# A change to a kernel

A Trainium2 kernel in raw Bass for eight cores. Each change is traced through the code before it is run; then its result is given, and at the end why.

## The inputs

From the reference program:

~~~python
D_MODEL = 1024
BATCH = 32
SEQ = 256
DEPTH = 1
DEC_BATCH = 4
DEC_SEQ = 2048
PAST_LEN = 512
GRID_W = 64
N_HEADS = 8
HEAD_DIM = 64
D_ATT = N_HEADS * HEAD_DIM
N_POOL_GROUPS = 4
POOL_WINDOWS = (2, 4, 8, 16)
D_POOL = 512
POOL_GROUP_DIM = D_POOL // N_POOL_GROUPS
N_BRANCHES = 2
D_IN = D_POOL + 3 * D_ATT + N_BRANCHES * D_MODEL
D_FF = 2816
NA_KH = 8
NA_KW = 16
Q_BLOCK = 128
N_MOD = 9
EPS = 1e-6
NEG = -1e30
kernel_name = "hybrid_pool_natten_macaron_step"
def setup_inputs(seed: int = 0) -> dict:
    key = jax.random.key(seed)
    ks = jax.random.split(key, 32)
    f32 = jnp.float32
    def nrm(k, shape, scale=1.0):
        return jax.random.normal(k, shape, f32) * scale
    def gain(k, shape):
        return 1.0 + 0.1 * jax.random.normal(k, shape, f32)
    D = D_MODEL
    return {
        "x_prompt": nrm(ks[0], (BATCH, SEQ, D)),
        "x_sample": nrm(ks[1], (DEC_BATCH, DEC_SEQ, D)),
        "cache_k": nrm(ks[2], (DEC_BATCH, DEPTH, PAST_LEN, N_HEADS, HEAD_DIM)),
        "cache_v": nrm(ks[3], (DEC_BATCH, DEPTH, PAST_LEN, N_HEADS, HEAD_DIM)),
        "c": nrm(ks[4], (DEC_BATCH, D)),
        "c_ctx": nrm(ks[5], (D,)),
        "w_ada": nrm(ks[6], (DEPTH, D, N_MOD * D), D ** -0.5),
        "b_ada": nrm(ks[7], (DEPTH, N_MOD * D), 0.02),
        "g_ff1": gain(ks[8], (DEPTH, D)),
        "w_ff1_in": nrm(ks[9], (DEPTH, D, 2 * D_FF), D ** -0.5),
        "w_ff1_out": nrm(ks[10], (DEPTH, D_FF, D), D_FF ** -0.5),
        "g_mix": gain(ks[11], (DEPTH, D)),
        "w_in": nrm(ks[12], (DEPTH, D, D_IN), D ** -0.5),
        "q_gain": gain(ks[13], (DEPTH, HEAD_DIM)),
        "k_gain": gain(ks[14], (DEPTH, HEAD_DIM)),
        "w_pool": nrm(ks[15], (DEPTH, N_POOL_GROUPS, POOL_GROUP_DIM, POOL_GROUP_DIM), POOL_GROUP_DIM ** -0.5),
        "pool_scale": gain(ks[16], (DEPTH, D_POOL)),
        "rpb": nrm(ks[17], (DEPTH, N_HEADS, 2 * NA_KH - 1, 2 * NA_KW - 1), 0.1),
        "w_br_pool": nrm(ks[18], (DEPTH, D_POOL, D), D_POOL ** -0.5),
        "w_br_att": nrm(ks[19], (DEPTH, D_ATT, D), D_ATT ** -0.5),
        "w_out": nrm(ks[20], (DEPTH, D, D), D ** -0.5),
        "g_ff2": gain(ks[21], (DEPTH, D)),
        "w_ff2_in": nrm(ks[22], (DEPTH, D, 2 * D_FF), D ** -0.5),
        "w_ff2_out": nrm(ks[23], (DEPTH, D_FF, D), D_FF ** -0.5),
    }
~~~

## The kernel

This version passes the check below. Parts that the changes do not touch are left out, as marked.

~~~python
import contextlib
import numpy as np
import concourse.bass as bass
import concourse.mybir as mybir
from concourse.bass_utils import run_bass_kernel_spmd
F32 = mybir.dt.float32
BF16 = mybir.dt.bfloat16
AF = mybir.ActivationFunctionType
ALU = mybir.AluOpType
D = 1024
DFF = 2816
NJ = DFF // 128
NBLK = NJ // 2
# ... lines 14 to 55 left out
    for which in range(2):
# ... lines 57 to 86 left out
def weave(main, total_main, side, total_side):
    m = s = 0.0
    alive = True
    for cost in main:
        m += cost
        while alive and s * total_main < m * total_side:
            try:
                s += next(side)
            except StopIteration:
                alive = False
    for _ in side:
        pass
def weave_gen(main, total_main, side, total_side):
    m = s = 0.0
    alive = True
    for cost in main:
        m += cost
        yield cost
        while alive and s * total_main < m * total_side:
            try:
                c = next(side)
# ... lines 108 to 112 left out
    for c in side:
# ... lines 114 to 121 left out
class Order:
    def __init__(self):
        self.steps = []
        self.nth = {}
        self.kinds = {}
# ... lines 127 to 134 left out
    def put(self, *step, bank=None):
        assert step not in self.nth, step
        self.nth[step] = self.kinds.get(step[0], 0)
        self.kinds[step[0]] = self.nth[step] + 1
# ... lines 139 to 143 left out
    def total(self, kind):
        return self.kinds[kind]
    def weight_sequence(self):
# ... lines 147 to 150 left out
        def win(half, nm):
            for u in range(2):
                seq.append((("win", half, nm, u), UIDX[("win", WCOL[nm] + u)]))
        def merge(half, jps):
            for jp in jps:
                seq.append((("g0", half, jp), UIDX[("win", 8 + jp)]))
                seq.append((("br", half, jp), UIDX[("br", jp)]))
                seq.append((("g1", half, jp), UIDX[("win", 12 + jp)]))
        def wo(half):
            for mu in range(4):
                seq.append((("wo", half, mu), UIDX[("wo", mu)]))
        ada = 12
        for b in range(NBLK):
            if b == 0:
                ff(0, b, ("ffg", "ffu"))
                seq += [(("ada", u), UIDX[("ada", u)]) for u in range(8, 12)]
                ff(0, b, ("ffd",))
            else:
                ff(0, b, ("ffg", "ffu", "ffd"))
                for _ in range(3):
                    if ada < 36:
                        seq.append((("ada", ada), UIDX[("ada", ada)]))
                        ada += 1
        for nm in ("q", "k", "p", "v"):
            win(0, nm)
        for nm in ("q", "k", "v"):
            win(1, nm)
        merge(0, [0])
        win(1, "p")
        merge(0, [1, 2, 3])
        merge(1, [0])
        wo(0)
        merge(1, [1, 2, 3])
        wo(1)
        for b in range(NBLK):
            ff(1, b, ("ffg", "ffu", "ffd"))
        return seq
    def load(self):
        while self.loaded < len(self.wseq) and self.free:
            slot = self.free.pop(0)
            self.slot.append(slot)
            self.uses[slot].append(self.loaded)
            self.put("wload", self.loaded)
            self.loaded += 1
    def landed(self, u):
        return self.uses[self.slot[u]].index(u) + 1
    def before(self, u):
        k = self.landed(u) - 1
        return self.uses[self.slot[u]][k - 1] if k else None
    def give_back(self, *tag):
        self.free.append(self.slot[self.wpos[tag]])
        self.load()
def norm_order(o, nm, stat_banks, gap=0):
    i = nm.i
    for c in range(8):
        o.put("sq", i, c)
        yield 1
    for _ in range(gap):
        yield 1
    o.put("stat", i, bank=stat_banks.next())
    for _ in range(gap - 1):
        yield 1
    o.put("rstd", i)
    yield 1
    for c in range(8):
        o.put("sc", i, c)
        if gap:
            yield 1
            if c:
                o.put("mod", i, c - 1)
        else:
            o.put("mod", i, c)
            yield 1
    if gap:
        yield 1
        o.put("mod", i, 7)
def ada_order(o, us, bank):
    for u in us:
        o.put("ada", u, bank=bank)
        o.give_back("ada", u)
# ... lines 231 to 239 stand in the diff
            try:
                next(side[0][1])
                k -= 1
            except StopIteration:
                side.pop(0)
    ntt = len(tiles)
    items = ff_items(which, ntt)
# ... lines 247 to 253 stand in the diff
            t = 2 if b == 1 else step + 1
            side.append((t, norm_order(o, NORMS[t], rings["B"], gap=4)))
        riders = []
# ... lines 257 to 262 stand in the diff
            o.put(*gu, bank=(rings["A"].next(), rings["A"].next()))
            if riders:
                o.put(*o.rider[gu], bank=rings["DN"].next())
                if jj == 1:
                    o.give_back("ada", riders[jj][0])
        if cur:
            gate_up(0)
            pump(3)
            if first and step == 0:
                run_all(norm_order(o, NORMS[1], rings["B"]))
            if first and step == 1:
                gate_up(1)
                bank = rings["C"].next()
                ada_order(o, range(8, 12), bank)
                o.put("adaev", 8, 4, bank=bank)
                o.put("der", 2)
        for m in range(8):
            if m == 4 and cur and not (first and step == 1):
                gate_up(1)
                pump(2)
            if prev:
# ... lines 284 to 290 stand in the diff
        if prev and which == 0 and prev[0] == NBLK - 1:
            t = tiles[prev[1]]
            if t < 4:
                o.put("spill", t)
            side.append((prev[1], norm_order(o, NORMS[5 + t], rings["B"], gap=4)))
        if prev and prev[1] == ntt - 1:
# ... lines 297 to 303 stand in the diff
    return side
def qk_order(o, half, nm, dense, stat):
    tiles = HALF_TILES[half] + ((4,) if half == 1 and nm == "k" else ())
    late = []
    for t in tiles:
        for hp in range(4):
            o.put("qk", half, nm, t, hp, bank=dense.next())
            late.append((half, nm, t, hp))
            if len(late) > 1:
                o.put("qkn", *late.pop(0), bank=stat.next())
            yield 2.0 * TT_ALL[t][1] / 512
    for u in range(2):
        o.give_back("win", half, nm, u)
    for x in late:
        o.put("qkn", *x, bank=stat.next())
def v_order(o, half, dense):
    o.put("vones", half)
    for i in range(NKV[half] // 128):
        o.put("v", half, i, bank=dense.next())
        yield 1.75
    for u in range(2):
        o.give_back("win", half, "v", u)
def pool_mix_order(o, half, g, dense):
    for ti in range(2):
        o.put("pmix", half, g, ti, bank=dense.next())
def p_order(o, half, dense, keep):
    late = []
    for g in range(4):
        if half == 0 and g == 0:
            o.put("ppad")
        if half == 1:
            o.put("phalo", g, bank=dense.next())
            yield 0.5
        for ti in range(2):
            o.put("p", half, g, ti, bank=dense.next())
            yield 1.75
        if g % 2 == 1:
            o.give_back("win", half, "p", g // 2)
        o.put("psum", half, g, 0)
        yield 0.25
        for x in late:
            pool_mix_order(o, half, x, dense)
        late = []
        for lvl in range(1, g + 1):
            o.put("psum", half, g, lvl)
            yield 0.25
        o.put("pedge", half, g)
        yield 0.25
        o.put("pdiff", half, g)
        yield 0.25
        if not keep:
            late.append(g)
    yield 0.25
    yield 0.25
    for x in late:
        pool_mix_order(o, half, x, dense)
def ctx_order(o):
    for n in range(16):
        o.put("cs", n)
        o.put("cexp", n)
        yield 1
        if n >= 1:
            o.put("cpv", n - 1)
        if n >= 2:
            o.put("cturn", n - 2)
        yield 1
    o.put("cturn", 14)
    o.put("cpv", 15)
    o.put("cturn", 15)
EBENTS = []
for _hp in range(4):
    for _b, _bs in EBTYPES:
        EBENTS.append((_hp, _b, _bs, sum(len(QTILES[e[1]]) * 256 for e in EBENTS), len(QTILES[_b]) * 256))
LATS = [(e, hp, b) for e, (hp, _tb, bs, _o, _w) in enumerate(EBENTS) for b in bs]
NLAT = len(LATS)
def lat_order(o):
    o.put("ebload", 0)
    o.put("ebload", 1)
    o.put("ebexp", 0)
    o.put("ebload", 2)
# ... lines 384 to 424 left out
def make_order():
# ... lines 426 to 433 left out
    o.put("stat", 0, bank=rings["B"].next())
# ... lines 435 to 437 left out
    o.put("rstd", 0)
# ... lines 439 to 446 left out
    while left and left[0][0] <= 2:
# ... lines 448 to 492 left out
SIGNALS = (
    "ld_cond ld_bada ld_gn ld_gains ld_cst ld_wpool ld_ident ld_vc ld_kct "
    "consts condb qg "
    "sq_a sq_p sq_v stat ln rstd sc_v sc_p xn_a xn_v "
# ... lines 497 to 503 left out
def build_program():
# ... lines 505 to 527 left out
    after, total, BANK = o.after, o.total, o.bank
    with es:
# ... lines 530 to 710 left out
        def tile_ready(q, i, c):
# ... lines 712 to 714 left out
            elif stage == 1:
                q.wait_ge(sig["up"], after("gu", 0, NBLK - 1, t, 1))
                q.wait_ge(sig["y"], after("dn", 0, NBLK - 1, t, c))
# ... lines 718 to 720 left out
        def scale_ready(q, i, c):
# ... lines 722 to 725 left out
            q.wait_ge(sig["rstd"], i + 1)
        block = es.enter_context(nc.Block())
        @block.tensor
        def tensor_program(e):
# ... lines 730 to 766 left out
            def stat(i):
                t = NORMS[i].tile
                n = TT_ALL[t][1]
                b = BANK["stat", i]
                take_bank(b, sig["ln"], after("rstd", i))
# ... lines 772 to 775 left out
                mm.then_inc(sig["stat"], 1)
# ... lines 777 to 972 left out
            do = dict(ada=ada, stat=stat, gu=gu, dn=dn, qk=qk, qkn=qkn, v=v, phalo=phalo, p=p, pmix=pmix, cs=cs,
# ... lines 974 to 978 left out
        def scalar_program(e):
# ... lines 980 to 988 left out
            def rstd(i):
# ... lines 990 to 995 left out
                q.wait_ge(sig["stat"], i + 1)
                e.activation(out=r, in_=bank_ap(BANK["stat", i])[:, 0:n], func=AF.Ln, bias=EPSC,
                             scale=1.0).then_inc(sig["ln"], 1)
                q.wait_ge(sig["ln"], i + 1)
                e.activation(out=r, in_=r, func=AF.Exp, scale=-0.5).then_inc(sig["rstd"], 1)
# ... lines 1001 to 1085 left out
            do = dict(sq=sq, rstd=rstd, mod=mod, gu=gu, qk=qk, qkn=qkn, v=v, pmix=pmix, cexp=cexp, ebexp=ebexp,
# ... lines 1087 to 1091 left out
        def vector_program(e):
# ... lines 1093 to 1239 left out
            def psum(half, g, lvl):
# ... lines 1241 to 1249 left out
                if lvl == 1:
                    q.wait_ge(sig["dn"], after("dn", 0, NBLK - 1, 4, 7))
# ... lines 1252 to 1426 left out
        def sync_program(e):
# ... lines 1428 to 1443 left out
            def spill(t):
                q.wait_ge(sig["y"], after("dn", 0, NBLK - 1, t, 7))
# ... lines 1446 to 1485 left out
            def out(t, m):
                t0, n, _c = TT_ALL[t]
                q.wait_ge(sig["y"], after("dn", 1, NBLK - 1, t, m))
# ... lines 1489 to 1633 left out
~~~

## The check

Each version is built for the chip and then run in the instruction-level simulator with its race detector on. The run must end, and the outputs must be finite and agree with the reference within bounds. A version can fail by a data race, a semaphore race, a deadlock, NaN or inf, wrong values, a read of memory that it has not written, or a refusal by the build. The simulator fills memory that was never written with NaN and refuses most reads of bytes that still belong to an earlier tile.

## Change 1, to the kernel above

~~~diff
--- before.py
+++ after.py
@@ -231,9 +231,8 @@
 def ff_items(which, ntt):
     if which == 0:
         begin = [(0, 0), (0, 1), (1, 0), (1, 1)] + [(b, t) for t in range(2, ntt) for b in (0, 1)]
-        end = [(b, t) for t in range(ntt) for b in (NBLK - 2, NBLK - 1)]
-        return begin + [(b, t) for b in range(2, NBLK - 2) for t in range(ntt)] + end
-    return [(b, t) for t in range(ntt) for b in (0, 1)] + [(b, t) for b in range(2, NBLK) for t in range(ntt)]
+        return begin + [(b, t) for b in range(2, NBLK) for t in range(ntt)]
+    return [(b, t) for b in range(NBLK) for t in range(ntt)]
 def ff_order(o, which, tiles, rings, side):
     def pump(k):
         while k > 0 and side:
@@ -247,7 +246,7 @@
     prev = None
     for cur in items + [None]:
         b, step = cur if cur else (NBLK, 0)
-        first, last = which == 0 and b == 0, b >= NBLK - 2
+        first, last = which == 0 and b == 0, b >= NBLK - 1
         while side and side[0][0] <= step and b == 0:
             pump(1)
         if which == 0 and cur in ((1, 1), (0, 2), (0, 3)):
@@ -257,6 +256,8 @@
         if which == 0 and 0 < b < 9 and 1 <= step <= 3:
             riders = [(12 + 3 * (b - 1) + step - 1, bb) for bb in range(2)]
         def gate_up(jj):
+            while side and o.kinds["stat"] > o.kinds["rstd"]:
+                pump(1)
             gu = ("gu", which, b, tiles[step], jj)
             if riders:
                 o.rider[gu] = ("adap",) + riders[jj]
@@ -284,7 +285,7 @@
                 o.put("dn", which, prev[0], tiles[prev[1]], m, bank=rings["DN"].next())
                 if which == 1 and prev[0] == NBLK - 1:
                     o.put("out", tiles[prev[1]], m)
-                pump(3 if last else 2)
+                pump(3 if last else 1 if b < 2 and cur != (1, 1) else 2)
         if cur and step == ntt - 1:
             o.give_back("ffg", which, b)
             o.give_back("ffu", which, b)
@@ -297,7 +298,7 @@
             o.give_back("ffd", which, prev[0])
             if which == 0 and prev[0] == 0:
                 o.put("mixconst")
-            if which == 0 and prev[0] == 8:
+            if which == 0 and prev[0] == 9:
                 for i in range(3, 9):
                     o.put("der", i)
         prev = cur
~~~

### Trace

1. The diff, in order.
 - `ff_items`: for `which == 0` the tail pairing of blocks `NBLK-2` and `NBLK-1` is dropped. For `which == 1` the head pairing of blocks 0 and 1 is dropped.
 - `last` becomes `b >= NBLK - 1`, which alters only the pump rate.
 - `gate_up` gains a loop that pumps `side` while more `stat` than `rstd` steps have been put. It touches order only, with bank ring B behind it.
 - The pump after each `dn` becomes 1 for `b < 2` except at `(1, 1)`.
 - `der` 3..8 moves from the end of block 8 to the end of block 9.
 No shape, access pattern, SBUF allocation or engine instruction body changes.

2. The item lists. `NJ = 22`, `NBLK = 11`. The wait `after("dn", 0, NBLK - 1, 4, 7)` names tile 4, so the first feed-forward has five tiles.
 - New list for `which == 0`: (0,0),(0,1),(1,0),(1,1),(0,2),(1,2),(0,3),(1,3),(0,4),(1,4), then (2,0)..(10,4). That is 10 + 45 = 55 = 11·5 items, each once. The assertion in `put` against a repeated step is met.
 - For `which == 1` it is plainly block-major.

3. Are the weights resident in time? `weight_sequence` gives `ffg, ffu, ffd` block by block, and `give_back` fires when `step == ntt - 1`.
 - The old tail held blocks 9 and 10 together through five tiles; the new one finishes 9 first. In `which == 1`, blocks 0 and 1 are likewise no longer held together.
 - The `which == 0` head, where two blocks and adas overlap, is unchanged.
 - Slots return in the same block sequence, no later relative to use than before. Demand on slots falls, so no new slot cycle appears.

4. Riders and `der`. With `0 < b < 9`, `step` 1..3, units are 12 + 3(b-1) + step - 1: b=1 gives 12..14 and b=8 gives 33..35, matching the 24 units after 12.
 - All are put by (8,3). `der` now goes out at `cur = (10,0)`, where `prev = (9,4)`.
 - Could a consumer come first? The mix norms are `NORMS[5 + t]`, appended when `prev[0] == 10`, first at `cur = (10,1)`. Their `mod` steps follow `der` on the order list.
 - `der 2`, put at `first and step == 1`, is untouched.
 The later `der` therefore still precedes the printed norms that need it.

5. The new loop in `gate_up`. Are the keys present? `o.put("stat", 0, ...)` and `o.put("rstd", 0)` run in `make_order`, ahead of the feed-forward items as printed; both keys exist.
 - Does it end? `pump(1)` drives `side[0][1]`, and on `StopIteration` pops it. A generator stopped between `stat` and `rstd` reaches `rstd` in at most three more yields. If `side` empties, the loop ends.
 - Only `side[0]` is part-run, so a second pending `stat` cannot hide behind it.
 Extra pumps only pull a norm's steps forward in one common list.

6. Does norm order still match the counters? The scalar program waits `sig["stat"], i + 1` and `sig["ln"], i + 1`, so norms must be put with i ascending. `side` is FIFO: at (1,1) t=2, at (0,2) t=3, at (0,3) t=4, and later 5 + t in tile order. `run_all(norm_order(o, NORMS[1], ...))` stands at (0,0), before any of these appends. The counters hold.

7. Slower pumping: can a tile's `gu` precede its normalised input?
 - A gapped norm yields 8 + 4 + 3 + 1 + 8 + 1 = 25 times. At (1,1) the rate stays 2, but NORMS[2] is appended at that item, giving 3 + 2 + 16 = 21 pumps; four yields remain.
 - At (0,2) the line `while side and side[0][0] <= step and b == 0: pump(1)` drains the rest before `gate_up(0)`.
 - NORMS[3] is appended at (0,2): 13 pumps there and 13 at (1,2), and (0,3) drains any remainder. NORMS[4] likewise before (0,4).
 - In `which == 1` every first visit to a tile has `b == 0`, so the same line acts on entries keyed by step.
 Lower rates cannot starve a gate matmul.

8. The end of `which == 0`, where less pumping occurs per tile. NORMS[5] is appended after (10,1) and gets 3 + 2 + 24 = 29 pumps at (10,2): complete. NORMS[6] completes at (10,3), NORMS[7] at (10,4).
 - NORMS[8] is appended after (10,4). The `None` item has no `gate_up`, so 24 pumps: it stops after `sc` 7, with `mod` 6 and 7 still due. NORMS[9] follows unstarted.
 - Formerly NORMS[8] was finished by then, so `left` had only key 4. Now it holds keys 3 and 4.
 - `while left and left[0][0] <= 2` leaves both for later lines, which are left out. A threshold of 2 allows for tiles 3 and 4 remaining, and FIFO order keeps NORMS[8] ahead. How they are woven before half 1 uses tile 3 is not printed.

9. Overwriting the normalised tile while `gu` reads it. `tile_ready` stage 1 waits `sig["up"], after("gu", 0, NBLK - 1, t, 1)` and `sig["y"], after("dn", 0, NBLK - 1, t, c)`. In the new list (10,t) is still the last item on tile t, so these still name the last reader and writer. `spill` and `out` use the same last block. `psum` waits for `dn` of (10,4), the last of all.

10. Hidden buffers between gate and down stages: their indexing is left out. The transitions now used, (b,t) to (b,t+1) and (b,4) to (b+1,0), already occurred in blocks 2..8, and the new tail has no other kind. A tile's two accumulations move further apart.

11. PSUM. Ring draws remain in list order, and `take_bank(b, sig["ln"], after("rstd", i))` records the release by looked-up count. The Trainium skill says engines must be kept off one bank and quadrant by semaphore; these waits come from the new order, not fixed numbers.

12. Weighing. No printed line yields a race, a missing producer or a cycle. The riskiest new access is NORMS[8]'s late `mod` 6 and 7 into tile 3 beyond the feed-forward; the printed `tile_ready` waits close its overwrite side, while its reader's placement rests on unseen lines. The forecast is that the check will pass, with a late norm or hidden buffer indexing as the remaining risk.

Verdict before the run: it passes the check (chance of passing: 77 in 100).

### Result

The version passed the check. It also gave the right result on a Trainium2 chip.

## Why change 1 passed

A near version deadlocked:

~~~text
DeadlockException: Deadlock detected!
simulate(): machine quiescent with 5 timeline(s) still parked — deadlock:
  Core 0: PE waits for ACT, ACT waits for PE.
  Core 0: PE is stuck at I-800 (EventSemaphore, just before kernel.py:746): s_ln (Sem116) is 4 and must be >= 5. ACT I-10952 (Activation, kernel.py:996) would add 1, but comes 3 instructions after I-10949, where ACT is stuck; 9 more instructions would add to it.
  Core 0: ACT is stuck at I-10949 (EventSemaphore, just before kernel.py:1017): s_gate (Sem126) is 14 and must be >= 15. PE I-815 (Matmult, kernel.py:739) would add 1, but comes 15 instructions after I-800, where PE is stuck; 183 more instructions would add to it.
[cut]
~~~

From that version to this one:

~~~diff
--- before.py
+++ after.py
@@ -257,4 +257,6 @@
             riders = [(12 + 3 * (b - 1) + step - 1, bb) for bb in range(2)]
         def gate_up(jj):
+            while side and o.kinds["stat"] > o.kinds["rstd"]:
+                pump(1)
             gu = ("gu", which, b, tiles[step], jj)
             if riders:
~~~

The place to break is the gap between a norm's `stat` and its `rstd`. The order list puts `stat`, then with `gap=4` three bare yields, then `rstd`. A `gu` put inside that gap stands ahead of that `rstd` on ACT's queue, and the slower pumping leaves a generator parked there: in the near version NORMS[4] gets 3 + 2 + 8 = 13 pumps at (0,3), and the thirteenth stops just after its `stat`.

The near version lacks only the two lines in `gate_up`. Its message shows the cycle. PE waits for `s_ln` to be 5, an increment that ACT makes in `rstd` by the `Ln` activation with `.then_inc(sig["ln"], 1)`. ACT cannot reach it: it stands earlier, waiting for `s_gate` to be 15. PE would supply that only 15 instructions after the place where it is stuck. So PE holds a bank wait for a norm whose `rstd` ACT has queued behind a gate result that PE has queued behind the bank wait. There are two `gu` steps to an item, so the fifteenth gate is the first `gu` of (1,3), the step put right after NORMS[4] was parked. The wait therefore stands in that `gu` or its rider; its line is not printed.

`while side and o.kinds["stat"] > o.kinds["rstd"]: pump(1)` puts the pending `rstd` before any `gu`, so ACT's order has the `Ln` first and the cycle cannot form. The rule comes from the code and the message: both in-order queues follow one list, and that list must put a bank's release before work that depends on it where the releasing engine would otherwise wait for that work first.

The trace in hindsight. The forecast was right, but no step names the deadlock that the new loop prevents. Step 5 is nearest: it shows the loop ends with `rstd` put, yet judges it "Extra pumps only pull" steps forward, missing that this order is what averts the cycle. Step 11 rests on "These waits come from the new order", which the near version also had while it deadlocked. Step 7 asks only about starved input: "Lower rates cannot starve a gate matmul"; its 21 and 25 recount correctly, and so does its 13 at (0,2), a count that stops a norm just after `stat`. Its 13 at (1,2) is false, since the new loop adds three pumps there to reach `rstd`. Step 8's 24 holds, but its 29 at (10,2) leaves out one pump that the loop makes before the second `gate_up`, so the count is 30. Steps 8 and 10 rest on left-out lines; the pass settles both doubts. Neither miscount changes a conclusion, because the extra pumps only bring the norms forward; no other false step was found.

To carry over. When a change alters how side work is interleaved in a shared issue order, check whether a matmul can be put between a PSUM bank's fill and the step that releases that bank, with the releasing engine waiting on that matmul.
